# A change to a kernel

A Trainium2 kernel in raw Bass. Each change is traced through the code before it is run; then its result is given, and at the end why.

## The inputs

From the reference program:

~~~python
D_MODEL = 1024
BATCH = 1
SEQ = 1024
DEPTH = 1
POOL_WIDTH = D_MODEL // 2
POOL_GROUPS = 4
POOL_GROUP_DIM = POOL_WIDTH // POOL_GROUPS
POOL_WINDOWS = (2, 4, 8, 16)
N_HEADS = 8
HEAD_DIM = 64
ATTN_WIDTH = N_HEADS * HEAD_DIM
KV_DIM = HEAD_DIM
IDX_HEADS = 8
IDX_DIM = 64
TOPK_MAX = 256
ROPE_THETA = 500000.0
ROT_DIM = HEAD_DIM // 4
Q_BLOCK = 128
EPS = 1e-6
IN_SIZES = (
    POOL_WIDTH,
    POOL_WIDTH,
    ATTN_WIDTH,
    KV_DIM,
    KV_DIM,
    ATTN_WIDTH,
    IDX_HEADS * IDX_DIM,
    IDX_DIM,
    IDX_HEADS,
    D_MODEL,
    D_MODEL,
)
IN_WIDTH = 2 * POOL_WIDTH + 2 * ATTN_WIDTH + 2 * KV_DIM + IDX_HEADS * IDX_DIM + IDX_DIM + IDX_HEADS + 2 * D_MODEL
kernel_name = "hybrid_pool_dsa_gated_block"
_drawn_inputs = setup_inputs
def setup_inputs(seed: int = 0) -> dict:
    key = jax.random.key(seed)
    ks = jax.random.split(key, 16)
    f32 = jnp.float32
    x = jax.random.normal(ks[0], (BATCH, SEQ, D_MODEL), f32)
    c = jax.random.normal(ks[1], (BATCH, D_MODEL), f32)
    offsets = jax.random.randint(ks[2], (BATCH, 1), 0, 1024, dtype=jnp.int32)
    positions = offsets + jnp.arange(SEQ, dtype=jnp.int32)[None, :]
    w_ada = jax.random.normal(ks[3], (DEPTH, D_MODEL, 3 * D_MODEL), f32) * (0.5 * D_MODEL ** -0.5)
    b_ada = jax.random.normal(ks[4], (DEPTH, 3 * D_MODEL), f32) * 0.02
    norm_gain = 1.0 + 0.02 * jax.random.normal(ks[5], (DEPTH, D_MODEL), f32)
    w_in = jax.random.normal(ks[6], (DEPTH, D_MODEL, IN_WIDTH), f32) * D_MODEL ** -0.5
    w_pool_group = jax.random.normal(ks[7], (DEPTH, POOL_GROUPS, POOL_GROUP_DIM, POOL_GROUP_DIM), f32) * POOL_GROUP_DIM ** -0.5
    pool_scale = 1.0 + 0.02 * jax.random.normal(ks[8], (DEPTH, POOL_WIDTH), f32)
    q_norm_gain = 1.0 + 0.02 * jax.random.normal(ks[9], (DEPTH, HEAD_DIM), f32)
    k_norm_gain = 1.0 + 0.02 * jax.random.normal(ks[10], (DEPTH, HEAD_DIM), f32)
    w_branch_a = jax.random.normal(ks[11], (DEPTH, POOL_WIDTH, D_MODEL), f32) * POOL_WIDTH ** -0.5
    w_branch_b = jax.random.normal(ks[12], (DEPTH, ATTN_WIDTH, D_MODEL), f32) * ATTN_WIDTH ** -0.5
    w_out = jax.random.normal(ks[13], (DEPTH, D_MODEL, D_MODEL), f32) * D_MODEL ** -0.5
    return {"x": x, "c": c, "positions": positions, "w_ada": w_ada, "b_ada": b_ada,
            "norm_gain": norm_gain, "w_in": w_in, "w_pool_group": w_pool_group,
            "pool_scale": pool_scale, "q_norm_gain": q_norm_gain, "k_norm_gain": k_norm_gain,
            "w_branch_a": w_branch_a, "w_branch_b": w_branch_b, "w_out": w_out}
def setup_inputs(seed=0):
    import zlib
    import numpy as np
    out = dict(_drawn_inputs(seed))
    spreads = {}
    factors = {'b_ada': 6.435,
     'norm_gain': 8.0,
     'pool_scale': 8.0,
     'q_norm_gain': 8.0,
     'k_norm_gain': 8.0}
    for name, (base, spread) in spreads.items():
        noise = np.random.default_rng([zlib.crc32(name.encode()), seed]).standard_normal(out[name].shape)
        drawn = base * np.exp(spread * noise) if base else spread * noise
        out[name] = __import__('jax').numpy.asarray(drawn.astype(out[name].dtype))
    for name, factor in factors.items():
        out[name] = (out[name] * factor).astype(out[name].dtype)
    return out
~~~

## The kernel

This version passes the check below. Parts that the changes do not touch are left out, as marked.

~~~python
from contextlib import ExitStack
import numpy as np
import concourse.bass as bass
from concourse import mybir
F32, F32R, BF16, I32, U8 = (mybir.dt.float32, mybir.dt.float32r, mybir.dt.bfloat16, mybir.dt.int32, mybir.dt.uint8)
ACT, ALU, AX = mybir.ActivationFunctionType, mybir.AluOpType, mybir.AxisListType
P = 128
D = 1024
L = 1024
NT = L // P
KD = D // P
HALF = 512
H, HD = 8, 64
# ... lines 14 to 17 left out
FREE_BLOCKS = TOPK // P
NSEL = NT - FREE_BLOCKS
# ... lines 20 to 22 left out
CW = 256
# ... lines 24 to 36 left out
def bias_own(b):
    first = score_at(b) if b >= FREE_BLOCKS else score_at(NT) + P * b
    return slice(first, first + keys(b))
def hybrid_layer(nc, x, c, positions, w_ada, b_ada, norm_gain, w_in, w_pool_group, pool_scale,
# ... lines 41 to 44 left out
    def cols(src, first, kt=KD):
# ... lines 46 to 58 left out
    G_ORDER = [("gb", i) for i in range(4)] + [("ga", i) for i in range(4)]
# ... lines 60 to 76 left out
    NG = len(G_ORDER)
# ... lines 78 to 80 left out
    PRODUCTS = 7
    BLOCKS = 8
# ... lines 83 to 89 stand in the diff
    WA_PARTS = [(), (0,), (1, 2), (3,)]
    MASK_T = {49: 2, 50: 3, 52: 4, 53: 5, 55: 6, 56: 7}
# ... lines 92 to 130 left out
    for i in range(2):
        pp_uses += [("ua", i, u) for u in range(4)]
    for i in range(2):
        pp_uses += [("za", i, u) for u in range(4)]
# ... lines 135 to 141 stand in the diff
    pp_bank += [n % 2 for n in range(WA_FIRST)]
    GATE_AT = {2 * n + 28: n for n in range(16)}
# ... lines 144 to 160 left out
    pp_at = {use: n for n, use in enumerate(pp_uses)}
    pp_prev, pp_done, pp_sig = [], [], []
    last_in, na, nv, full = {}, 0, 0, 0
    for n, use in enumerate(pp_uses):
# ... lines 165 to 189 left out
    for use in QI_SINGLE:
# ... lines 191 to 221 left out
    ps_at, ps_done, ps_prev, na, nv = {}, [], [], 0, 0
    for n, (key, who) in enumerate(ps_uses):
        ps_at[key] = n
# ... lines 225 to 230 left out
    with ExitStack() as ctx:
        def alloc(stack, name, shape, dt=F32):
            return stack.enter_context(nc.sbuf_tensor(name, shape, dt))
        def sb(name, shape, dt=F32):
            return alloc(ctx, name, shape, dt)
        def sem(name):
            return ctx.enter_context(nc.semaphore(name))
# ... lines 238 to 255 left out
        w_idx = sb("w_idx", [P, NT, H])
        rope_a, rope_b = sb("rope_a", [P, H, ROT]), sb("rope_b", [P, H, ROT])
        recip_n = sb("recip_n", [P, 16])
# ... lines 259 to 265 stand in the diff
        kT = sb("kT", [P, 2, L], F32R)
        v2 = sb("v2", [P, NT, 2 * HD], F32R)
        w_raw = sb("w_raw", [P, RAW, 4, CW])
        w_hi, w_lo = sb("w_hi", [P, 2, KD, CW], F32R), sb("w_lo", [P, 2, KD, CW], F32R)
# ... lines 270 to 276 left out
        (scale_w, shift_far), (hT_hi, hT_lo), att, (mT_hi, mT_lo) = zone(
            64,
            lambda s: (alloc(s, "scale_w", [P, KD, D]), alloc(s, "shift_far", [P, KD, L])),
            lambda s: (alloc(s, "hT_hi", [P, KD, L], F32R), alloc(s, "hT_lo", [P, KD, L], F32R)),
            lambda s: dict(
                q_row=alloc(s, "q_row", [P, H * HD]), z_row=alloc(s, "z_row", [P, 2, H * HD]),
# ... lines 283 to 329 left out
        def tenants_c(s):
            with ExitStack() as k:
                ua, win = alloc(k, "ua", [P, 2, L]), alloc(k, "win", [P, 2, L])
# ... lines 333 to 338 left out
            with ExitStack() as k:
                z_silu, pooled_0 = alloc(k, "z_silu", [P, 4, HALF]), alloc(k, "pooled_0", [P, 2, L], F32R)
# ... lines 341 to 349 left out
            with ExitStack() as k:
                late_b = alloc(k, "late_b", [P, 4, HALF])
# ... lines 352 to 354 left out
            with ExitStack() as k:
                stage = alloc(k, "stage", [P, 4, HALF])
# ... lines 357 to 368 left out
            with ExitStack() as k:
                w_sum = alloc(k, "w_sum", [P, 3, 4, P])
# ... lines 371 to 385 left out
        pp = [ctx.enter_context(nc.psum_tensor(f"pp{i}", [P, 512], F32)) for i in range(2)]
        pt = [ctx.enter_context(nc.psum_tensor(f"pt{i}", [P, 512], F32)) for i in range(2)]
        ps = [ctx.enter_context(nc.psum_tensor(f"ps{i}", [P, 1024], F32)) for i in range(2)]
# ... lines 389 to 407 left out
        pp_full, pp_free_a, pp_free_v = sem("pp_full"), sem("pp_free_a"), sem("pp_free_v")
        pt_full, pt_free_a, pt_free_v = sem("pt_full"), sem("pt_free_a"), sem("pt_free_v")
        ps_full, ps_free_a, ps_free_v = sem("ps_full"), sem("ps_free_a"), sem("ps_free_v")
# ... lines 411 to 420 left out
        pooled, pooled_hi, ua_used, mix_full = sem("pooled"), sem("pooled_hi"), sem("ua_used"), sem("mix_full")
# ... lines 422 to 429 stand in the diff
        ma_full = sem("ma_full")
        sg_out, sga_in = [sem(f"sg_out{i}") for i in range(G_STAGE)], [sem(f"sga_in{i}") for i in range(4)]
# ... lines 432 to 447 left out
        def wait_done(eng, done, sem_a, sem_v):
            if done[0]:
                eng.wait_ge(sem_a, done[0])
            if done[1]:
                eng.wait_ge(sem_v, done[1])
        def wait_out(eng, n):
# ... lines 454 to 456 left out
            if OUT_HOME[n] == "pp":
                eng.wait_ge(pp_full, pp_sig[pp_at[("out", n)]])
                return pp[0]
            eng.wait_ge(out_full, n + 1)
# ... lines 461 to 479 stand in the diff
                return s3[:, 0, k, :], s3[:, 1, k, :]
            if l < 8:
                return s1[:, 0, k, :], s1[:, 1, k, :]
            return hT_hi[:, k, HALF:L], hT_lo[:, k, HALF:L]
        def sum_temps(k):
# ... lines 485 to 491 stand in the diff
        def x_block(n):
# ... lines 493 to 502 left out
        def _(sp):
# ... lines 504 to 543 left out
            def load_sum(l):
                to, sem_in, _ = sum_slot(l)
                sp.dma_start(to, s_dram[l * P:(l + 1) * P, :]).then_inc(sem_in, 16)
            def store_gated(c, what):
                kind, i = G_ORDER[c]
                m, f = G_OUT[what]
                n = out_number(c, what)
                r = (2 * i + m) * P
                sp.wait_ge(g_gated, n + 1)
                sp.dma_start((sga_dram if kind == "ga" else sgb_dram)[r:r + P, f * HALF:(f + 1) * HALF],
                             stage[:, n % G_STAGE, :]).then_inc(sg_out[n % G_STAGE], 16)
# ... lines 555 to 590 left out
            for i in range(2):
                sp.wait_ge(sum_out[i], 96)
            sp.wait_ge(s_lo, 4)
            for l in range(3):
                load_sum(l)
            for l in range(3, 6):
                sp.wait_ge(s_lo, 4 + l - 2)
# ... lines 598 to 614 stand in the diff
                if chunk == NG - 1:
                    for u in range(4):
                        sp.wait_ge(ya_moved[u], 32)
                    sp.wait_ge(w_lo_done, first_wa)
# ... lines 619 to 625 stand in the diff
            for r in range(3, 6):
# ... lines 627 to 633 stand in the diff
            assert nxt == first_wa + 4
            for i in range(4):
                sp.wait_ge(zb_spilled[i], ZB_SLOTS[i])
            for s in range(G_STAGE):
                sp.wait_ge(sg_out[s], 16 * len(range(s, 4 * NG, G_STAGE)))
            for n in range(3):
                load_sga(n)
            sp.wait_ge(pp_full, PP_HT)
# ... lines 642 to 644 left out
            sp.wait_ge(bias_ready, NSEL + 1)
# ... lines 646 to 699 left out
        def split_piece_hi(act, n):
            hi, _, raw = split_home(n)
            act.wait_ge(raw_in[n % RAW], raw_ready[n])
            nc.scalar.activation(hi, raw, ACT.Copy).then_inc(w_hi_done, 1)
        def split_piece_lo(pool, n):
            hi, lo, raw = split_home(n)
            pool.wait_ge(w_hi_done, hi_through[n])
            nc.gpsimd.tensor_tensor(lo, raw, hi.bitcast(F32), ALU.subtract).then_inc(w_lo_done, 1)
# ... lines 708 to 725 left out
        assert sum(WB_AFTER.values()) == 3 * KA
# ... lines 727 to 735 stand in the diff
        def _(pe):
            def pp_claim(use):
# ... lines 738 to 744 stand in the diff
                    wait_done(pe, pt_done[n - 2], pt_free_a, pt_free_v)
                return pt[n % 2]
            def ps_claim(key):
                n = ps_at[key]
                if ps_prev[n] is not None:
                    wait_done(pe, ps_done[ps_prev[n]], ps_free_a, ps_free_v)
                return ps[ps_bank[n]]
            def product(o, a_hi, a_lo, b_hi, b_lo, first, last):
                nc.tensor.matmul(o, a_hi, b_hi, start=first, stop=False)
                nc.tensor.matmul(o, a_hi, b_lo, start=False, stop=False)
                return nc.tensor.matmul(o, a_lo, b_hi, start=False, stop=last)
            def rows_step(o, t, ci, k, width):
                s, tok = slot(ci), slice(t * P, (t + 1) * P)
                return product(o[:, 0:width], hT_hi[:, k, tok], hT_lo[:, k, tok],
                               w_hi[:, s, k, 0:width], w_lo[:, s, k, 0:width], k == 0, k == KD - 1)
            def pair_step(o, act_hi, act_lo, t, k):
                tok = slice(t * P, (t + 1) * P)
# ... lines 762 to 771 stand in the diff
                pe.wait_ge(y_done, 2 * b + 2)
                o = pt_claim(("yb", b)) if b >= YB_PT else pp_claim(("yb", b))
# ... lines 774 to 1013 left out
            def channel_chunk(kind, i):
                ci = name_of[(kind, i)]
# ... lines 1016 to 1025 stand in the diff
                for m in range(2):
                    g = 2 * i + m
                    for f in range(2):
                        channels(("za", i, 2 * m + f), ci, m, f, hT_hi, hT_lo, KD)
                    pe.wait_ge(pooled_hi, g + 1)
# ... lines 1031 to 1036 stand in the diff
                        product(ps[0][:, tok], wg_hi[:, g, :], wg_lo[:, g, :], own[:, 0, tok], own[:, 1, tok],
                                True, True).then_inc(mix_full, 1)
            def g_side(j, k):
                first, last = slice(0, HALF), slice(HALF, L)
                if j == 0:
                    return hT_hi[:, k, first], hT_lo[:, k, first]
                if j == 1:
                    return s2[:, 0, k, :], s2[:, 1, k, :]
# ... lines 1045 to 1063 stand in the diff
                b = q % BLOCKS
                for k in range(4):
                    if c == 0 and j in S_ORDER:
                        pe.wait_ge(s_lo, S_ORDER[j] + k + 1)
# ... lines 1068 to 1106 left out
            def branch_a(q):
# ... lines 1108 to 1116 left out
                s, tok, ch = slot(ci), slice(f * HALF, (f + 1) * HALF), slice(m * P, (m + 1) * P)
# ... lines 1118 to 1214 left out
            for i, t in WO_ORDER:
# ... lines 1216 to 1224 left out
                tok = slice(t * P, (t + 1) * P)
# ... lines 1226 to 1233 left out
        def _(act):
# ... lines 1235 to 1260 left out
            def ht_hi(n):
                k = n % KD
                act.wait_ge(u_done, n - KD + 1 if n >= KD else KD + n + 1)
                nc.scalar.activation(h_block(hT_hi, n), x_block(n), ACT.Identity, bias=shift[:, k:k + 1],
                                     scale=1.0).then_inc(hT_hi_done, 1)
# ... lines 1266 to 1279 left out
                        x_turned(m)
            for t in range(NT // 2, NT):
# ... lines 1282 to 1288 stand in the diff
                    act.wait_ge(sum_out[0], 96)
                    act.wait_ge(s_lo, 3)
                if g >= 2:
                    act.wait_ge(mix_full, 2 * (g - 1))
                nc.scalar.activation(pooled_in[g % 2][:, 0, :], win[:, 0, :], ACT.Copy).then_inc(pooled_hi, 1)
            def yb_hi(b):
                o = pt_take(("yb", b)) if b >= YB_PT else pp_take(("yb", b))
                nc.scalar.activation(yT_hi[:, :, b * P:(b + 1) * P], o[:].rearrange("p (k q) -> p k q", q=P),
                                     ACT.Copy).then_inc(pt_free_a if b >= YB_PT else pp_free_a, 1)
            def free_key_tiles():
# ... lines 1299 to 1304 left out
                last.then_inc(ps_free_a, 1)
                for t in (0, 1):
                    o = pp_take(("kv", 0, t))
                    nc.scalar.activation(kr[:, t, :], o[:, 0:KR_W], ACT.Copy, scale=rx[:, t:t + 1]).then_inc(pp_free_a, 1)
# ... lines 1309 to 1431 left out
            def counts(k, first=None, last=NT):
                act.wait_ge(cand_ready, k + 1)
                for b in range(COUNT_FROM[k] if first is None else first, last):
                    n = b - FREE_BLOCKS
                    act.drain()
                    done = nc.scalar.activation(ps[1][:, 0:keys(b)], score[:, score_at(b):score_at(b + 1)], ACT.Sign, scale=-1.0,
                                                bias=cand[:, n:n + 1].bitcast(F32), accum_out=cnt_a[:, n:n + 1])
                if last == NT:
                    done.then_inc(counted, 1)
# ... lines 1441 to 1453 left out
            act.wait_ge(rel_used, NSEL * H)
            for s in range(4):
                act.wait_ge(zb_spilled[s], ZB_SLOTS[s])
            def ua_unit(n):
                i, u = n // 4, n % 4
                m, f = UNITS[u]
                g = 2 * i + m
# ... lines 1461 to 1488 stand in the diff
                    act.wait_ge(ya_moved[l - 4], 32)
                nc.scalar.activation(sum_home(l)[0], raw, ACT.Copy).then_inc(s_hi, 1)
            def block_hi(q):
                c, j = divmod(q, PRODUCTS)
                if q >= BLOCKS:
                    product_done(act, q - BLOCKS)
                else:
                    act.wait_ge(pp_full, chunk_done(name_of[("za", q // 4)]))
                if j in (0, 2, 6):
                    n = g_piece[c][j > 0]
# ... lines 1499 to 1506 stand in the diff
                if c:
                    summed(act, c - 1, 2)
                else:
                    act.wait_ge(s_lo, 4 + 4)
# ... lines 1511 to 1571 stand in the diff
            ya_store(7)
            block_hi(4)
            block_hi(5)
            def ya_high(r):
# ... lines 1576 to 1579 left out
                nc.scalar.activation(yT_hi[:, g, f * HALF:(f + 1) * HALF], ya_in[:, r % 3, :], ACT.Copy).then_inc(ya_hi, 1)
            def tie_copy(b):
# ... lines 1582 to 1584 left out
                nc.scalar.activation(eqT[b % 2][:, 0:keys(b)], o[:, 0:keys(b)], ACT.Copy).then_inc(pt_free_a, 1)
            for c in range(NG):
# ... lines 1587 to 1593 stand in the diff
                            gated(c - 1, "12")
# ... lines 1595 to 1601 stand in the diff
                            block_hi(5 + 2 * j)
                    elif q + PRODUCTS < PRODUCTS * NG:
# ... lines 1604 to 1617 left out
                    if (c, j) in G_SEARCH:
# ... lines 1619 to 1625 stand in the diff
            gated(NG - 1, "12")
            tie_copy(MASK_T[PRODUCTS * NG - 1])
            def branch_a_copy(n):
# ... lines 1629 to 1632 left out
                nc.scalar.activation(a_out[:, n % 2, :], o[:], ACT.Copy).then_inc(pp_free_a, 1)
# ... lines 1634 to 1638 left out
            def q_split_hi(b):
# ... lines 1640 to 1642 left out
                nc.scalar.activation(q_stk[:, :, 0:HD], q_row[:].rearrange("p (h d) -> p h d", d=HD),
                                     ACT.Copy).then_inc(stk_hi, 1)
# ... lines 1645 to 1721 left out
        def _(pool):
# ... lines 1723 to 1759 left out
            def ya_rest(n):
                g, f = n // 2, n % 2
                tok = slice(f * HALF, (f + 1) * HALF)
# ... lines 1763 to 1799 left out
            split_chunk_lo(pool, name_of[("ua", 0)])
            split_chunk_lo(pool, name_of[("ua", 1)])
# ... lines 1802 to 1808 stand in the diff
                    pool.wait_ge(pooled, g)
                cur, s, side = ua[:, g % 2, :], 1, 0
                while s < w:
                    nxt = win[:, side, :]
                    gp.tensor_copy(nxt[:, 0:s], cur[:, 0:s])
                    gp.tensor_tensor(nxt[:, s:L], cur[:, s:L], cur[:, 0:L - s], ALU.add)
# ... lines 1815 to 1824 stand in the diff
                gp.tensor_tensor(own[:, 1, :], win[:, 0, :], own[:, 0, :].bitcast(F32), ALU.subtract).then_inc(pooled, 1)
            def block_lo(q):
                c, j = divmod(q, PRODUCTS)
                pool.wait_ge(g_hi, q + 1)
# ... lines 1829 to 1835 stand in the diff
                p0, p1 = (w_raw[:, n % RAW, :, :] for n in g_piece[c])
                for n in g_piece[c]:
                    pool.wait_ge(raw_in[n % RAW], raw_ready[n])
                b11, b12, b21, b22 = p0[:, :, 0:P], p0[:, :, P:CW], p1[:, :, 0:P], p1[:, :, P:CW]
                t3, t2, t1 = (w_sum[:, i, :, :] for i in range(3))
                q = PRODUCTS * c
                gp.tensor_tensor(t3, b22, b12, ALU.subtract).then_inc(w_sum_done, 1)
                pool.drain()
# ... lines 1844 to 1859 stand in the diff
                f, g = r // GROUPS, r % GROUPS
                if r == 0:
                    product_done(pool, PRODUCTS * (NG - 1) + 3)
                pool.wait_ge(ya_hi, r + 1)
                tok = slice(f * HALF, (f + 1) * HALF)
                gp.tensor_tensor(yT_lo[:, g, tok], ya_in[:, r % 3, :], yT_hi[:, g, tok].bitcast(F32), ALU.subtract).then_inc(ya_lo, 1)
# ... lines 1866 to 1871 stand in the diff
                gp.tensor_tensor(t3, hT_hi[:, 4 + k, f0].bitcast(F32), hT_lo[:, 4 + k, f0].bitcast(F32), ALU.add)
                pool.drain()
                gp.tensor_tensor(t1, t0, t1, ALU.add)
                gp.tensor_tensor(t0, t2, t0, ALU.subtract)
                pool.drain()
                gp.tensor_tensor(t2, t1, t2, ALU.subtract)
# ... lines 1878 to 1896 stand in the diff
            for r in range(6):
# ... lines 1898 to 1901 left out
            def q_split_lo(b):
                pool.wait_ge(stk_hi, b + 1)
                gp.tensor_tensor(q_stk[:, :, HD:2 * HD], q_row[:].rearrange("p (h d) -> p h d", d=HD),
                                 q_stk[:, :, 0:HD].bitcast(F32), ALU.subtract).then_inc(stk_lo, 1)
            def gated_a(n):
# ... lines 1907 to 1909 left out
                pool.wait_ge(pp_free_a, pp_done[pp_at[("wa", i, u)]][0])
                pool.wait_ge(sga_in[n % 4], 16 * (n // 4 + 1))
                gp.tensor_tensor(stage[:, n % 4, :], a_out[:, n % 2, :], stage[:, n % 4, :], ALU.mult).then_inc(ma_full, 1)
                pool.wait_ge(ma_full, n + 1)
                pool.dma_start(ma_dram[r:r + P, f * HALF:(f + 1) * HALF], stage[:, n % 4, :]).then_inc(ma_out[n % 4], 16)
# ... lines 1915 to 1957 left out
            for n in range(16):
                i, m, f = UNITS_B[n]
                tok = slice(f * HALF, (f + 1) * HALF)
# ... lines 1961 to 1967 left out
        def _(dve):
# ... lines 1969 to 2033 left out
            v.scalar_tensor_tensor(gmul[:], ps[ps_bank[ps_at["scale"]]][:, 0:KD], 1.0, col[:, 0:KD], ALU.add,
                                   ALU.mult).then_inc(ps_free_v, 1)
# ... lines 2036 to 2216 left out
            def count(first, last, at_least):
# ... lines 2218 to 2225 left out
            def search(k):
                count(0, COUNT_FROM[k] - FREE_BLOCKS, None)
                narrow(k)
# ... lines 2229 to 2263 left out
            def search_take():
                first = min(COUNT_FROM) - FREE_BLOCKS
# ... lines 2266 to 2277 left out
            v.tensor_scalar(cand[:], thr[:], bit_i[:, 0:1], None, ALU.bitwise_xor).then_inc(cand_ready, 1)
            dve.drain()
# ... lines 2280 to 2287 stand in the diff
                v.tensor_tensor(t3, hT_hi[:, 4 + k, f0].bitcast(F32), hT_lo[:, 4 + k, f0].bitcast(F32), ALU.add)
                dve.drain()
                v.tensor_tensor(t1, t0, t1, ALU.add)
                v.tensor_tensor(t0, t2, t0, ALU.subtract)
                dve.drain()
                v.tensor_tensor(t2, t1, t2, ALU.subtract)
                dve.drain()
                v.tensor_tensor(t3, t3, t2, ALU.subtract).then_inc(sum_ready, 1)
            def sum_2_low(k):
                dve.wait_ge(s_hi, k + 1)
                v.tensor_tensor(s2[:, 1, k, :], sum_temps(k)[2], s2[:, 0, k, :].bitcast(F32), ALU.subtract).then_inc(s_lo, 1)
            def sum_low(l):
                hi, lo = sum_home(l)
                dve.wait_ge(s_hi, 4 + l + 1)
                v.tensor_tensor(lo, sum_slot(l)[0], hi.bitcast(F32), ALU.subtract).then_inc(s_lo, 1)
            def branch_y(n):
                g = n // 2
                dve.wait_ge(mix_full, n + 1)
                dve.wait_ge(pp_free_a, pp_done[pp_at[("za", n // 4, n % 4)]][0])
# ... lines 2307 to 2309 left out
            def middle(c, j):
                first, two, three = (parts[:, i, :] for i in range(3))
                if j == 1:
                    dve.drain()
                    dve.wait_ge(pp_free_a, pp_done[pp_at[("g", c, 0)]][0])
                product_done(dve, PRODUCTS * c + j)
                o = g_bank(c, j)
# ... lines 2317 to 2336 stand in the diff
            sums(1)
            sum_2_low(0)
            search(1)
# ... lines 2340 to 2364 stand in the diff
            sum_low(5)
# ... lines 2366 to 2412 left out
                    dve.sem_inc(pt_free_v if OUT_HOME[n] == "pt" else pp_free_v, 1)
# ... lines 2414 to 2424 left out
            for c in range(NG):
# ... lines 2426 to 2441 left out
                if c == NG - 2:
                    search_check()
# ... lines 2444 to 2450 stand in the diff
                if c == NG - 2:
# ... lines 2452 to 2485 left out
            def merge_low(n):
                i, m, f = UNITS_B[n]
                tok = slice(f * HALF, (f + 1) * HALF)
# ... lines 2489 to 2507 left out
                    v.tensor_tensor_reduce(prob[i % 4][:, 0:keys(b)], ps[ps_bank[ps_at[("S", i)]]][:, 0:keys(b)],
                                           bias[:, bias_own(b)], -ATT_SCALE, 3.0e38, ALU.add, ALU.min,
                                           neg_max[:, i % 4:i % 4 + 1]).then_inc(logit_done, 1)
# ... lines 2511 to 2563 left out
~~~

## The check

Each version is built for the chip and then run in the instruction-level simulator with its race detector on. The run must end, and the outputs must be finite and agree with the reference within bounds. A version can fail by a data race, a semaphore race, a deadlock, NaN or inf, wrong values, a read of memory that it has not written, or a refusal by the build. The simulator fills memory that was never written with NaN and refuses most reads of bytes that still belong to an earlier tile.

## Change 1, to the kernel above

~~~diff
--- before.py
+++ after.py
@@ -83,7 +83,7 @@
     G_OUT = {"11": (0, 0), "22": (1, 1), "21": (0, 1), "12": (1, 0)}
     G_STAGE = 3
     def out_number(c, what):
-        return 4 * c + ("11", "22", "21", "12").index(what)
+        return 4 * c + ("11", "21", "22", "12").index(what)
     HEADS = NT * H
     WA_FIRST = 4
     WA_STEP = {4 * (n - WA_FIRST) + 3: n for n in range(WA_FIRST, 16)}
@@ -135,7 +135,8 @@
     for chunk in range(NG):
         pp_uses += [("g", chunk, j) for j in range(PRODUCTS)]
     PP_HT = len(pp_uses)
-    pp_bank = [n % 2 for n in range(PP_HT - NG * PRODUCTS)]
+    pp_bank = [n % 2 for n in range(PP_HT - NG * PRODUCTS - 16)]
+    pp_bank += [n % 4 for n in range(8)] + [n % 2 for n in range(8)]
     for chunk in range(NG):
         pp_bank += [(PRODUCTS * chunk + j) % 4 for j in range(PRODUCTS)]
     pp_uses += [("wa", n // 4, n % 4) for n in range(WA_FIRST)]
@@ -259,7 +260,7 @@
         cnt, thr = sb("cnt", [P, NSEL]), sb("thr", [P, NSEL], I32)
         cnt_a = sb("cnt_a", [P, NSEL])
         negative, above = sb("negative", [P, NSEL], I32), sb("above", [P, 3, NSEL], I32)
-        cand, accept = sb("cand", [P, NSEL], I32), sb("accept", [P, NSEL], I32)
+        cand = sb("cand", [P, NSEL], I32)
         bit_i = sb("bit_i", [P, 35], I32)
         need = sb("need", [P, 2])
         neg_max, row_sum, row_inv = sb("neg_max", [P, 4]), sb("row_sum", [P, 2 * H]), sb("row_inv", [P, 2, 4])
@@ -422,8 +423,9 @@
         ya_hi, ya_lo, ya_done = sem("ya_hi"), sem("ya_lo"), sem("ya_done")
         ya_moved = [sem(f"ya_moved{i}") for i in range(4)]
         sum_ready, sum_2_ready, s_hi, s_lo = sem("sum_ready"), sem("sum_2_ready"), sem("s_hi"), sem("s_lo")
+        win_summed, win_scaled = sem("win_summed"), sem("win_scaled")
         sum_out = [sem(f"sum_out{i}") for i in range(2)]
-        sum_back = [sem(f"sum_back{i}") for i in range(4)]
+        sum_back, sum_late = [sem(f"sum_back{i}") for i in range(3)], sem("sum_late")
         w_sum_done, g_hi, g_lo = sem("w_sum_done"), sem("g_hi"), sem("g_lo")
         g_gated = sem("g_gated")
         cand_ready, counted = sem("cand_ready"), sem("counted")
@@ -461,19 +463,23 @@
             return ps[0][:, HALF:2 * HALF]
         w_hi_blocks = w_hi[:].rearrange("p s k c -> p (s k c)").rearrange("p (b k c) -> p b k c", k=4, c=P)
         w_lo_blocks = w_lo[:].rearrange("p s k c -> p (s k c)").rearrange("p (b k c) -> p b k c", k=4, c=P)
+        accept = pt[0][:, 0:NSEL].bitcast(I32)
         def product_done(eng, q):
             c, j = divmod(q, PRODUCTS)
             eng.wait_ge(pp_full, pp_sig[pp_at[("g", c, j)]])
         def summed(eng, c, j):
             eng.wait_ge(pp_free_v, pp_done[pp_at[("g", c, j)]][1])
+        def pp_home(n):
+            b = pp_bank[n]
+            return pp[b] if b < 2 else ps[0][:, (b - 2) * HALF:(b - 1) * HALF]
         def g_bank(c, j):
             b = pp_bank[pp_at[("g", c, j)]]
             return pp[b][:] if b < 2 else ps[0][:, (b - 2) * HALF:(b - 1) * HALF]
         def sum_slot(l):
             if l < 6:
                 return sum_a[:, l % 3, :], sum_back[l % 3], 16 * (l // 3 + 1)
-            n = l - 6 if l < 10 else l - 8
-            return late_b[:, n, :], sum_back[n], 16 * {6: 3, 7: 3, 8: 3, 9: 1, 10: 4, 11: 2}[l]
+            n = (l - 6) % 4
+            return late_b[:, n, :], sum_late, {6: 64, 10: 96}.get(l)
         def sum_home(l):
             k = l % 4
             if l < 4:
@@ -485,7 +491,7 @@
             if k == 2:
                 return tuple(late_b[:, i, :] for i in range(4))
             first = sum_a if k == 0 else sum_b
-            return first[:, 0, :], first[:, 1, :], first[:, 2, :], z_silu[:, k % 2, :]
+            return first[:, 0, :], first[:, 1, :], first[:, 2, :], z_silu[:, k, :]
         V_POS, V_SIN, V_MEAN, V_RSQRT = 1, 2, 3, 4
         SCALE_PE = (0, 3)
         SHIFT_PE = 3
@@ -598,17 +604,16 @@
                 load_sum(l)
             load_piece(nxt)
             sp.wait_ge(mix_full, 2 * GROUPS)
-            sp.wait_ge(s_lo, 4 + 6)
             for l in range(6, 10):
                 load_sum(l)
             for l in range(10, 12):
-                sp.wait_ge(s_lo, 4 + l - 1)
+                sp.wait_ge(s_lo, 4 + l - 3)
                 load_sum(l)
             load_piece(nxt + 1)
             nxt += 2
             for chunk in range(NG):
                 if chunk:
-                    store_gated(chunk - 1, "21")
+                    store_gated(chunk - 1, "22")
                     store_gated(chunk - 1, "12")
                 load_piece(nxt)
                 nxt += 1
@@ -619,7 +624,7 @@
                     for r in range(3):
                         load_ya(r)
                 store_gated(chunk, "11")
-                store_gated(chunk, "22")
+                store_gated(chunk, "21")
                 if chunk < NG - 1:
                     load_piece(nxt)
                     nxt += 1
@@ -627,7 +632,7 @@
                 load_ya(r)
             sp.wait_ge(q_spilled, 16 * NT)
             load_q(0)
-            store_gated(NG - 1, "21")
+            store_gated(NG - 1, "22")
             for r in range(6, 8):
                 load_ya(r)
             store_gated(NG - 1, "12")
@@ -727,9 +732,9 @@
         Q_STEPS = {b: 1 if b < NT - 1 else 2 for b in range(FREE_BLOCKS, NT)}
         assert sum(Q_STEPS.values()) * H == (len(Q_ORDER) - Q_FIRST) * KD
         COUNT_FROM = [4] * 3 + [5] * 28
-        G_SEARCH = {(0, 4): 14, (6, 0): 30}
+        G_SEARCH = {}
         for n in range(15):
-            G_SEARCH[1 + n // 3, 2 * (n % 3)] = 15 + n
+            G_SEARCH[1 + n // 3, 2 * (n % 3)] = 16 + n
         NORM_TILE = {2: 0, 3: 1, 6: 2, 7: 3}
         NORM_LATE = range(len(NORM_TILE), NT)
         @block.tensor
@@ -738,7 +743,7 @@
                 n = pp_at[use]
                 if pp_prev[n] is not None:
                     wait_done(pe, pp_done[pp_prev[n]], pp_free_a, pp_free_v)
-                return pp[pp_bank[n]]
+                return pp_home(n)
             def pt_claim(key):
                 n = pt_at[key]
                 if n >= 2:
@@ -762,10 +767,10 @@
                 return product(o[:], act_hi[:, k, tok], act_lo[:, k, tok], w_hi[:, :, k, :], w_lo[:, :, k, :],
                                k == 0, k == KD - 1)
             def channels(use, ci, m, f, act_hi, act_lo, kt):
-                o = pp_claim(use)
+                o = pp_claim(use)[:, 0:HALF]
                 s, tok, ch = slot(ci), slice(f * HALF, (f + 1) * HALF), slice(m * P, (m + 1) * P)
                 for k in range(kt):
-                    last = product(o[:], w_hi[:, s, k, ch], w_lo[:, s, k, ch], act_hi[:, k, tok], act_lo[:, k, tok],
+                    last = product(o, w_hi[:, s, k, ch], w_lo[:, s, k, ch], act_hi[:, k, tok], act_lo[:, k, tok],
                                    k == 0, k == kt - 1)
                 last.then_inc(pp_full, 1)
             def yb_transposes(b):
@@ -1016,10 +1021,10 @@
                 pe.wait_ge(w_lo_done, pieces_through[ci])
                 for u, (m, f) in enumerate(UNITS):
                     channels((kind, i, u), ci, m, f, hT_hi, hT_lo, KD)
+            pe.wait_ge(ps_free_a, ps_done[ps_at[("idx", NT - 1, H - 1)]][0])
             for i in range(2):
                 channel_chunk("ua", i)
             pe.wait_ge(wg_lo_done, 1)
-            pe.wait_ge(ps_free_a, ps_done[ps_at[("idx", NT - 1, H - 1)]][0])
             for i in range(2):
                 ci = name_of[("za", i)]
                 pe.wait_ge(w_lo_done, pieces_through[ci])
@@ -1031,6 +1036,8 @@
                     pe.wait_ge(pooled, g + 1)
                     if g:
                         pe.wait_ge(ya_done, 2 * g)
+                    else:
+                        pe.wait_ge(pp_free_a, pp_done[pp_at[("ua", 1, 3)]][0])
                     own = pooled_in[g % 2]
                     for f in range(2):
                         tok = slice(f * HALF, (f + 1) * HALF)
@@ -1045,19 +1052,18 @@
                 if j == 2:
                     return hT_hi[:, 4 + k, first], hT_lo[:, 4 + k, first]
                 if j == 3:
+                    return hT_hi[:, 4 + k, last], hT_lo[:, 4 + k, last]
+                if j == 4:
                     return s3[:, 0, k, :], s3[:, 1, k, :]
-                if j == 4:
+                if j == 5:
                     return s1[:, 0, k, :], s1[:, 1, k, :]
-                if j == 5:
-                    return hT_hi[:, 4 + k, last], hT_lo[:, 4 + k, last]
                 return hT_hi[:, k, last], hT_lo[:, k, last]
-            S_ORDER = {1: 0, 3: 4, 4: 8, 6: 12}
+            S_ORDER = {1: 0, 4: 4, 5: 8, 6: 12}
             def gate_product(c, j):
                 q = PRODUCTS * c + j
                 n = pp_at[("g", c, j)]
-                if pp_prev[n] is not None:
-                    wait_done(pe, pp_done[pp_prev[n]], pp_free_a, pp_free_v)
-                else:
+                wait_done(pe, pp_done[pp_prev[n]], pp_free_a, pp_free_v)
+                if c == 0 and pp_bank[n] >= 2:
                     pe.wait_ge(ya_done, 2 * GROUPS)
                 o = g_bank(c, j)
                 pe.wait_ge(g_lo, q + 1)
@@ -1282,7 +1288,11 @@
                 square(t)
             def pp_take(use):
                 act.wait_ge(pp_full, pp_sig[pp_at[use]])
-                return pp[pp_bank[pp_at[use]]]
+                return pp_home(pp_at[use])
+            def window_scale(g):
+                w, side = 2 << g, g % 2
+                act.wait_ge(win_summed, g + 1)
+                nc.scalar.activation(win[:, 1 - side, w:L], win[:, side, w:L], ACT.Copy, scale=1.0 / w).then_inc(win_scaled, 1)
             def pooled_round(g):
                 act.wait_ge(ua_used, g + 1)
                 if g == 1:
@@ -1461,28 +1471,31 @@
                 if g >= 2:
                     act.wait_ge(ua_used, g - 1)
                 o = pp_take(("ua", i, u))
-                nc.scalar.activation(ua[:, g % 2, f * HALF:(f + 1) * HALF], o[:], ACT.Copy).then_inc(pp_free_a, 1)
+                nc.scalar.activation(ua[:, g % 2, f * HALF:(f + 1) * HALF], o[:, 0:HALF], ACT.Copy).then_inc(pp_free_a, 1)
             def za_unit(n):
                 o = pp_take(("za", n // 4, n % 4))
                 if n >= 4:
                     act.wait_ge(ya_moved[n % 4], 16)
+                elif n != 2:
+                    act.wait_ge(sum_out[n % 2], 96)
                 nc.scalar.activation(z_silu[:, n % 4, :], o[:], ACT.Silu).then_inc(pp_free_a, 1)
             def ya_store(n):
                 g, f = n // 2, n % 2
                 act.wait_ge(ya_done, n + 1)
                 act.dma_start(ya_dram[g * P:(g + 1) * P, f * HALF:(f + 1) * HALF], z_silu[:, n % 4, :]).then_inc(ya_moved[n % 4], 16)
             def sums_out(k):
-                if k == 2:
-                    act.wait_ge(sum_2_ready, 1)
+                if k >= 2:
+                    act.wait_ge(sum_2_ready, k - 1)
                 else:
-                    act.wait_ge(sum_ready, min(k + 1, 3))
+                    act.wait_ge(sum_ready, k + 1)
                 t0, t1, t2, t3 = sum_temps(k)
                 nc.scalar.activation(s2[:, 0, k, :], t2, ACT.Copy).then_inc(s_hi, 1)
                 for l, t in ((k, t0), (4 + k, t1), (8 + k, t3)):
                     act.dma_start(s_dram[l * P:(l + 1) * P, :], t).then_inc(sum_out[k % 2], 16)
             def sum_high(l):
                 raw, sem_in, count = sum_slot(l)
-                act.wait_ge(sem_in, count)
+                if count:
+                    act.wait_ge(sem_in, count)
                 if l == 0:
                     act.wait_ge(pooled, GROUPS)
                 if 4 <= l < 8:
@@ -1499,8 +1512,8 @@
                     act.wait_ge(raw_in[n % RAW], raw_ready[n])
                     raw = w_raw[:, n % RAW, :, (j == 6) * P:(j == 6) * P + P]
                 else:
-                    act.wait_ge(w_sum_done, 4 * c + {1: 2, 3: 1, 4: 3, 5: 4}[j])
-                    raw = w_sum[:, {1: 1, 3: 0, 4: 2, 5: 0}[j], :, :]
+                    act.wait_ge(w_sum_done, 4 * c + {1: 2, 3: 3, 4: 1, 5: 4}[j])
+                    raw = w_sum[:, {1: 1, 3: 1, 4: 0, 5: 2}[j], :, :]
                 nc.scalar.activation(w_hi_blocks[:, q % BLOCKS, :, :], raw, ACT.Copy).then_inc(g_hi, 1)
             def first_part(c):
                 product_done(act, PRODUCTS * c)
@@ -1511,61 +1524,64 @@
                 nc.scalar.activation(parts[:, 0, :], g_bank(c, 0), ACT.Copy).then_inc(pp_free_a, 1)
             def gated(c, what):
                 to = stage[:, out_number(c, what) % G_STAGE, :]
-                summed(act, c, {"11": 2, "22": 4, "21": 5, "12": 6}[what])
+                summed(act, c, {"11": 2, "21": 4, "22": 5, "12": 6}[what])
                 nc.scalar.activation(to, to, ACT.Sigmoid).then_inc(g_gated, 1)
             sums_out(0)
+            counts(1)
             ua_unit(0)
-            counts(1)
             ua_unit(1)
             sums_out(1)
+            ua_unit(2)
             counts(2)
-            ua_unit(2)
             sums_out(2)
+            window_scale(0)
+            ua_unit(3)
             counts(3)
-            ua_unit(3)
+            pooled_round(0)
             split_chunk_hi(act, name_of[("za", 0)])
-            pooled_round(0)
+            ua_unit(4)
             counts(4)
-            ua_unit(4)
             ua_unit(5)
             sums_out(3)
             counts(5)
+            counts(6)
+            window_scale(1)
             ua_unit(6)
-            counts(6)
+            counts(7)
             ua_unit(7)
             split_chunk_hi(act, name_of[("za", 1)])
             pooled_round(1)
-            counts(7)
-            for i in range(2):
-                act.wait_ge(sum_out[i], 96)
-            act.wait_ge(s_lo, 4)
+            counts(8)
             za_unit(0)
-            counts(8)
             za_unit(1)
+            window_scale(2)
             counts(9)
+            za_unit(2)
+            counts(10)
             pooled_round(2)
-            za_unit(2)
             ya_store(0)
             ya_store(1)
-            counts(10)
             za_unit(3)
             counts(11)
+            za_unit(4)
             ya_store(2)
             ya_store(3)
-            za_unit(4)
             counts(12)
+            window_scale(3)
             za_unit(5)
             pooled_round(3)
             counts(13)
             ya_store(4)
             ya_store(5)
+            za_unit(6)
+            counts(14)
+            for q in range(4):
+                block_hi(q)
             for l in range(3):
                 sum_high(l)
-            za_unit(6)
-            for q in range(4):
-                block_hi(q)
+            za_unit(7)
+            counts(15)
             sum_high(3)
-            za_unit(7)
             sum_high(4)
             sum_high(5)
             ya_store(6)
@@ -1587,7 +1603,7 @@
                 for j in range(PRODUCTS):
                     q = PRODUCTS * c + j
                     if j == 0 and c:
-                        gated(c - 1, "21")
+                        gated(c - 1, "22")
                     if j == 1:
                         first_part(c)
                         if c:
@@ -1595,7 +1611,7 @@
                     if j == 3:
                         gated(c, "11")
                     if j == 6:
-                        gated(c, "22")
+                        gated(c, "21")
                     if c == 0 and j < 3:
                         if j:
                             block_hi(4 + 2 * j)
@@ -1619,7 +1635,7 @@
                         counts(G_SEARCH[c, j])
             split_chunk_hi(act, chunks_wa + 1)
             ya_high(4)
-            gated(NG - 1, "21")
+            gated(NG - 1, "22")
             ya_high(5)
             ya_high(6)
             ya_high(7)
@@ -1802,7 +1818,7 @@
             pool.wait_ge(q_spilled, 16 * NT)
             for s in range(4):
                 pool.wait_ge(zb_spilled[s], ZB_SLOTS[s])
-            def window_mean(g):
+            def window_sum(g):
                 w = 2 << g
                 pool.wait_ge(pp_free_a, pp_at[("ua", g // 2, 2 * (g % 2) + 1)] + 1)
                 if g:
@@ -1815,10 +1831,11 @@
                     pool.drain()
                     cur, s, side = nxt, 2 * s, 1 - side
                 other = win[:, side, :]
-                gp.tensor_scalar(other[:, w:L], cur[:, w:L], 1.0 / w, None, ALU.mult)
-                gp.tensor_tensor(other[:, 0:w], cur[:, 0:w], recip_n[:, 0:w], ALU.mult)
-                pool.drain()
-                gp.tensor_tensor(win[:, 0, :], other, ua[:, g % 2, :], ALU.subtract).then_inc(ua_used, 1)
+                gp.tensor_tensor(other[:, 0:w], cur[:, 0:w], recip_n[:, 0:w], ALU.mult).then_inc(win_summed, 1)
+            def window_rest(g):
+                pool.wait_ge(win_summed, g + 1)
+                pool.wait_ge(win_scaled, g + 1)
+                gp.tensor_tensor(win[:, 0, :], win[:, (g + 1) % 2, :], ua[:, g % 2, :], ALU.subtract).then_inc(ua_used, 1)
             def pooled_low(g):
                 pool.wait_ge(pooled_hi, g + 1)
                 own = pooled_in[g % 2]
@@ -1829,7 +1846,7 @@
                 if j in (0, 2, 6):
                     raw = w_raw[:, g_piece[c][j > 0] % RAW, :, (j == 6) * P:(j == 6) * P + P]
                 else:
-                    raw = w_sum[:, {1: 1, 3: 0, 4: 2, 5: 0}[j], :, :]
+                    raw = w_sum[:, {1: 1, 3: 1, 4: 0, 5: 2}[j], :, :]
                 gp.tensor_tensor(w_lo_blocks[:, q % BLOCKS, :, :], raw, w_hi_blocks[:, q % BLOCKS, :, :].bitcast(F32),
                                  ALU.subtract).then_inc(g_lo, 1)
             def weight_sums(c):
@@ -1844,16 +1861,13 @@
                 gp.tensor_tensor(t2, t3, b11, ALU.add).then_inc(w_sum_done, 1)
                 block_lo(q)
                 block_lo(q + 1)
+                pool.drain()
+                gp.tensor_tensor(t2, b21, t2, ALU.subtract).then_inc(w_sum_done, 1)
                 gp.tensor_tensor(t1, b12, b11, ALU.subtract).then_inc(w_sum_done, 1)
-                pool.wait_ge(w_sum_done, 4 * c + 3)
+                pool.wait_ge(w_sum_done, 4 * c + 4)
                 pool.sem_inc(w_lo_done, 1)
-                block_lo(q + 2)
-                block_lo(q + 3)
-                pool.drain()
-                gp.tensor_tensor(t3, b21, t2, ALU.subtract).then_inc(w_sum_done, 1)
-                block_lo(q + 4)
-                block_lo(q + 5)
-                block_lo(q + 6)
+                for j in range(2, PRODUCTS):
+                    block_lo(q + j)
                 pool.wait_ge(g_lo, q + 7)
                 pool.sem_inc(w_lo_done, 1)
             def ya_low(r):
@@ -1866,6 +1880,9 @@
             def sums(k):
                 t0, t1, t2, t3 = sum_temps(k)
                 f0, f1 = slice(0, HALF), slice(HALF, L)
+                if k == 3:
+                    pool.wait_ge(sum_out[1], 48)
+                    pool.wait_ge(s_lo, 2)
                 gp.tensor_tensor(t0, hT_hi[:, k, f1].bitcast(F32), hT_lo[:, k, f1].bitcast(F32), ALU.add)
                 gp.tensor_tensor(t1, hT_hi[:, 4 + k, f1].bitcast(F32), hT_lo[:, 4 + k, f1].bitcast(F32), ALU.add)
                 gp.tensor_tensor(t2, hT_hi[:, k, f0].bitcast(F32), hT_lo[:, k, f0].bitcast(F32), ALU.add)
@@ -1878,19 +1895,23 @@
                 pool.drain()
                 gp.tensor_tensor(t3, t3, t2, ALU.subtract).then_inc(sum_2_ready, 1)
             sums(2)
-            window_mean(0)
+            window_sum(0)
+            window_rest(0)
+            sums(3)
+            pooled_low(0)
+            window_sum(1)
             split_chunk_lo(pool, name_of[("za", 0)])
-            pooled_low(0)
-            window_mean(1)
+            window_rest(1)
             pooled_low(1)
-            window_mean(2)
+            window_sum(2)
             split_chunk_lo(pool, name_of[("za", 1)])
+            window_rest(2)
             pooled_low(2)
-            window_mean(3)
+            window_sum(3)
+            window_rest(3)
             pooled_low(3)
             pool.wait_ge(s_lo, 4)
-            for i in range(2):
-                pool.wait_ge(sum_out[i], 96)
+            pool.wait_ge(sum_out[1], 96)
             for c in range(NG):
                 weight_sums(c)
             split_chunk_lo(pool, chunks_wa)
@@ -2280,8 +2301,6 @@
             def sums(k):
                 t0, t1, t2, t3 = sum_temps(k)
                 f0, f1 = slice(0, HALF), slice(HALF, L)
-                if k == 3:
-                    dve.wait_ge(sum_out[1], 48)
                 v.tensor_tensor(t0, hT_hi[:, k, f1].bitcast(F32), hT_lo[:, k, f1].bitcast(F32), ALU.add)
                 v.tensor_tensor(t1, hT_hi[:, 4 + k, f1].bitcast(F32), hT_lo[:, 4 + k, f1].bitcast(F32), ALU.add)
                 v.tensor_tensor(t2, hT_hi[:, k, f0].bitcast(F32), hT_lo[:, k, f0].bitcast(F32), ALU.add)
@@ -2317,20 +2336,21 @@
                 if j == 1:
                     v.tensor_tensor(two, o, first, ALU.add).then_inc(pp_free_v, 1)
                     return
-                if j == 3:
+                if j == 4:
                     dve.drain()
-                    v.tensor_tensor(three, o, two, ALU.add).then_inc(pp_free_v, 1)
-                    return
-                if j == 4:
+                    v.tensor_tensor(three, o, two, ALU.add)
+                    dve.drain()
+                    o = g_bank(c, 3)
+                if j == 5:
                     v.tensor_tensor(two, o, two, ALU.add)
                     dve.drain()
-                what = {2: "11", 4: "22", 5: "21", 6: "12"}[j]
+                what = {2: "11", 4: "21", 5: "22", 6: "12"}[j]
                 n = out_number(c, what)
                 if n >= G_STAGE:
                     dve.wait_ge(sg_out[n % G_STAGE], 16 * (n // G_STAGE))
                 else:
                     dve.drain()
-                v.tensor_tensor(stage[:, n % G_STAGE, :], o, first if j == 2 else two if j == 6 else three, ALU.add).then_inc(pp_free_v, 1)
+                v.tensor_tensor(stage[:, n % G_STAGE, :], o, first if j == 2 else two if j == 6 else three, ALU.add).then_inc(pp_free_v, 2 if j == 4 else 1)
             dve.wait_ge(q_spilled, 16 * NT)
             sums(0)
             search(0)
@@ -2340,25 +2360,27 @@
             sum_2_low(1)
             search(2)
             sum_2_low(2)
-            search(3)
-            sums(3)
-            search(4)
+            for k in range(3, 6):
+                search(k)
             sum_2_low(3)
-            for k in range(5, 9):
+            for k in range(6, 9):
                 search(k)
             branch_y(0)
             branch_y(1)
             search(9)
             search(10)
+            search(11)
             branch_y(2)
             branch_y(3)
-            search(11)
             search(12)
+            search(13)
             branch_y(4)
             branch_y(5)
-            search(13)
-            for l in range(4):
+            search(14)
+            for l in range(3):
                 sum_low(l)
+            search(15)
+            sum_low(3)
             branch_y(6)
             branch_y(7)
             sum_low(4)
@@ -2444,7 +2466,6 @@
                 if c == NG - 1:
                     mask_end(3)
                     mask_begin(5)
-                middle(c, 3)
                 if c == 0:
                     for l in range(10, 12):
                         sum_low(l)
~~~

### Trace

**Step 1. Inventory.**
- `out_number`: order becomes 11, 21, 22, 12; this sets the slots of `stage`.
- `pp_bank`: the 8 "ua" uses go on banks n % 4, so `ps[0]` is used too; "za" stays on n % 2.
- `accept`: leaves SBUF and becomes `pt[0][:, 0:NSEL]` as int32.
- Semaphores: adds `win_summed`, `win_scaled`, `sum_late`; `sum_back` shrinks to 3.
- `pp_home` is new; `sum_slot` remaps l ≥ 6; `sum_temps(3)` takes `z_silu[3]`.
- SP: one `s_lo` wait goes, another is lowered; stores are reordered.
- `G_SEARCH`: searches 16 to 30.
- PE: the idx wait moves up; the first mix waits on ua(1,3); operands of products 3, 4, 5 rotate.
- ACT: `window_scale`, `za_unit` waits, `sums_out`, `sum_high`, weight selectors, new order.
- Pool: the window is split, `weight_sums` is reordered, `sums(3)` arrives.
- DVE: `sums(3)` leaves, `middle(c, 3)` merges into `middle(c, 4)`, searches are reordered.

**Step 2. Do the seven products still recombine?** Old pairs were s3 with t3 at j=3, s1 with t1 at j=4, and `hT[4+k, last]` with b21−t2 at j=5. New j=3 is `hT[4+k, last]` with `w_sum[1]`, j=4 is s3 with `w_sum[0]` (t3), and j=5 is s1 with `w_sum[2]` (t1). `gp.tensor_tensor(t2, b21, t2, ALU.subtract)` makes `w_sum[1]` the third sum. In `middle`, j=4 forms three = P4 + two and then 21 = P3 + three; j=5 forms two += P5 and 22 = P5 + three; j=6 gives P6 + two. These are the old four results.

**Step 3. Is t2 overwritten while a reader remains?** `block_lo(q + 1)` waits `g_hi` ≥ q+2, so ACT's `block_hi(q + 1)` has read t2. Pool's own read is followed by `pool.drain()`. The counts are t3=1, t2=2, new t2=3, t1=4, and ACT waits `{1: 2, 3: 3, 4: 1, 5: 4}`. The piece release waits 4c+4, after the sums that read p0. The next chunk rewrites t3 only after `g_lo` ≥ q+7.

**Step 4. Accounting when j=3 is not freed alone.** Bank q % 4 holds (c,3) and (c,4) apart. The last instruction increments `pp_free_v` by 2, so thresholds X+1 and X+2 are both reached after both reads. `product_done` for j=4 comes after product 3, since matmuls complete in program order. Product q=7 takes bank 3, previously (0,3); it needs only `middle(0, 4)`, whose product 4 is already issued. No cycle. Each DVE instruction has one PSUM input, and the drain makes `three` visible before it is read.

**Step 5. Stage slots.** For c=0 the numbers are 11→0, 21→1, 22→2, 12→3 (slot 0, after `sg_out[0]` ≥ 16). For c=7 they are 28 to 31. ACT gates in order 11, 21, 22, 12, and SP stores in that order, so `g_gated` ≥ n+1 names the right tile. `summed` uses 2, 4, 5, 6, matching `middle`.

**Step 6. `ps[0]` as a home of "ua".** Units 2, 3, 6, 7 use its two halves, each one bank. PE now waits for idx (NT−1, H−1) before `channel_chunk`. Unit 6 waits for unit 2's release through `pp_prev`. The mix for g=0 writes both halves after `pp_free_a` reaches ua(1,3). Gates (0,2) and (0,3) wait `ya_done` ≥ 8. `counts` writes `ps[1]` only. A PSUM bank conflict is excluded here.

**Step 7. Window split.** For g=0 the sum ends in `win[0]`; ACT scales into `win[1]`, columns 2:1024, and Pool fills 0:2. For g=1 the sum ends in `win[1]` and the output is `win[0]`. At g=3, w=16, side 1 again. The formula `win[:, (g + 1) % 2, :]` agrees. A drain precedes `win_summed`, and `window_rest` waits on both semaphores. Reuse of `win` waits `pooled` ≥ g. Scaling by 1/w is exact.

**Step 8. Sums.** Pool `sums(3)` writes `sum_b` after `sum_out[1]` ≥ 48 (the stores of k=1) and `s_lo` ≥ 2 (the low part of k=1). `sums_out(2)` and `(3)` wait `sum_2_ready` 1 and 2. `z_silu[0]`, `[1]`, `[3]` are rewritten by `za_unit` only after `sum_out` ≥ 96; `[2]` was no temporary. Of the two `sum_out` semaphores only `sum_out[1]` guards `weight_sums` directly now, but `pooled_round(1)` had waited `sum_out[0]` ≥ 96, and `pooled_low(1)` follows it.

**Step 9. Can `sum_late` be met by other increments?** Loads 6 to 9 reach 64 together. Load 10 needs `s_lo` ≥ 11, that is `sum_low(6)`, which follows ACT's wait for 64. It reuses slot 0, which held l=6. Load 11 needs 12 and reuses slot 1. The wait for 96 needs all six. Sharing the semaphore is safe since only full totals are awaited.

**Step 10. Deadlock on the reordered queues.**
- Start: counts(1) needs search(0); sums_out(1) needs DVE sums(1), which is next. counts(3) needs search(2), which needs counts(2).
- `sum_2_low(3)` comes after search(5) and needs sums_out(3), which precedes counts(5). Pool's sums(3) needs window_rest(0), hence window_scale(0), earlier on ACT.
- Middle: ua_unit(6) needs `ua_used` ≥ 2; window_scale(1) stands before it. branch_y(0) follows search(8), whose counts(8) precedes za_unit(0). ya_store(2) needs branch_y(3), after search(11); counts(11) is already issued.
- End: ya_store(5) needs search(13), counts(13) precedes it. counts(15) needs search(14) only. sum_low(0..2) stand before search(15), and sum_high(0..2) precede counts(15).

**Step 11. block_hi(0..3) now precedes sum_high(0..2): does a piece load wait behind the sums?** SP's later load waits `s_lo` ≥ 7. Counting back from `assert nxt == first_wa + 4`, two loads plus 15 in the loop put that load at the fourth gate piece, if the gates hold 16 pieces. Chunk 0's two pieces were loaded before. block_hi(3) needs `w_sum_done` 3, reached after g_hi 2. This holds.

**Step 12. Searches.** Counts 1 to 15 occur once each on ACT and 0 to 15 on DVE; `G_SEARCH` gives 16 to 30, ending at (5, 4), before `search_check` at c=6. The DVE lines that consume it are left out.

**Step 13. `accept` in PSUM.** A 4-byte type at an aligned start is a legal VectorE write, and one PSUM input is legal. The printed mask transposes begin at product 49, after the searches. The lines of `narrow` and of other `pt` claims are left out; two PSUM inputs would be a fault, but none is printed.

**Step 14. Weighing.** No printed line leads to a failure. The riskiest new access is PE writing "ua" into `ps[0]`, closed by the moved idx wait and the `pp_free_a` wait before the first mix. The remaining doubt is `accept` in `pt[0]`, whose users are unseen. The forecast is that the version should pass.

Verdict before the run: it passes the check (chance of passing: 80 in 100).

### Result

The version failed with a data race.

~~~text
RaceCondition: Single-core race (core 0)
WRITE(stage) without proper synchronization with prior op WRITE(late_b) that updates sum_late to 80, but this WRITE only waited on sum_late >= 64. The prior op is SDMA packets on HWDGE queue of SP (qSPDynamicHW) engines 0,1,2,3,4,5,6,7,8,9,10,11,12,13,14,15 (#64 on engine 0).
Prior Instruction I-147 :  SP DMACopy wait:S[s_lo]>=11 out=[dt.float32@late_b_set:[[2048, 128], [1, 512]]] in=[dt.float32@s_spill_set+655360:[[512, 128], [1, 512]]] queue=qSPDynamicHW mode=Copy oob_is_err=True cce_op=AluOpType.bypass single_packet=False ant_dge_precooked=True  update:S[sum_late]+=16
Current Instruction I-9446 : DVE TensorTensor out=[dt.float32@stage_set:[[2048, 128], [1, 512]]] in=[dt.float32@ps0_set:[[1024, 128], [1, 512]], dt.float32@parts_set:[[1536, 128], [1, 512]]] op=AluOpType.add  update:S[pp_free_v]++1
~~~

## Trying a fix

I-147 is the SP load whose source offset 655360 is 10 * 128 * 512, so l = 10. It waits `s_lo` >= 11 and raises `sum_late` to 80. I-9446 is DVE's `middle(0, 2)`: first half of `ps0`, first part of `parts`, tile 0 of `stage`. It is ordered only after 64. `stage` evidently shares the bytes of `late_b`. Formerly loads 10 and 11 took slots 2 and 3, leaving 0 and 1 for the early products; `n = (l - 6) % 4` puts them in 0 and 1, while DVE issues `sum_low(10)` only after `middle(0, 2)`. Step 9 checked the earlier sum in the slot, not the later tenant. This repair goes back to slots 2 and 3 of the old map, whose readers are `sum_low(8)` and `sum_low(9)`, hence `s_lo` 13 and 14. Delaying `middle(0, 2)` would rearrange more. Slot 1 gets the same cure.

~~~diff
--- before.py
+++ after.py
@@ -479,5 +479,5 @@
             if l < 6:
                 return sum_a[:, l % 3, :], sum_back[l % 3], 16 * (l // 3 + 1)
-            n = (l - 6) % 4
+            n = l - 6 if l < 10 else l - 8
             return late_b[:, n, :], sum_late, {6: 64, 10: 96}.get(l)
         def sum_home(l):
@@ -608,5 +608,5 @@
                 load_sum(l)
             for l in range(10, 12):
-                sp.wait_ge(s_lo, 4 + l - 3)
+                sp.wait_ge(s_lo, 4 + l - 1)
                 load_sum(l)
             load_piece(nxt + 1)
~~~

Tiles 0 and 1 of `stage` no longer meet loads 10 and 11; tile 2 is first written by `middle(0, 5)`, after `sum_low(10)` and `sum_low(11)`. `sum_late` still gives 64 and 96, because load 10 follows the wait for 64. The later `s_lo` waits delay the following piece load, but the passing version had the same 13 and 14. The main remaining risk is a hidden second fault, likely around `accept` in `pt[0]` or the moved searches. Chance of passing: 82 in 100.

The patched version failed with a data race.

~~~text
RaceCondition: Single-core race (core 0)
WRITE(yT_lo) without proper synchronization with prior op READ(s3) which is PE instruction #2388, but this WRITE is only synchronized with PE instructions through #2385.
Prior Instruction I-3267 :  PE Matmult out=[dt.float32@pp1_set:[[512, 128], [1, 512]]] in=[dt.float32r@s3_set:[[4096, 128], [1, 512]], dt.float32r@w_lo_set+2560:[[4096, 128], [1, 128]]] start_tensor_calc=False stop_tensor_calc=False tile_size=(128, 128) tile_position=(0, 0) 
Current Instruction I-8201 :  PL TensorTensor wait:S[ya_hi]>=1 out=[dt.float32r@yT_lo_set:[[4096, 128], [1, 512]]] in=[dt.float32@ya_in_set:[[1536, 128], [1, 512]], dt.float32@yT_hi_set:[[4096, 128], [1, 512]]] op=AluOpType.subtract  update:S[ya_lo]++1
~~~

### A second try, on top of the first

The run got past the first race: the `stage` fault is gone, and another that it hid now shows. I-8201 is Pool's `ya_low(0)`, writing `yT_lo` over bytes that `s3` held. I-3267 reads `s3` into `pp1` with weights at 2560 = 5 * 512, block 5: product 53, that is (7, 4), bank 53 % 4 = 1. PE instruction #2388 is its third matmul; Pool is ordered only through #2385, before the first matmul of product 53. `ya_low` waits for `PRODUCTS * (NG - 1) + 3`, where `s3` used to be read last. The change moved `s3` in `g_side` from j = 3 to j = 4 and left this wait. It has to name product 53; that one wait at r = 0 serves every later `ya_low`. The other printed product waits do not depend on the place of `s3` or `s1`.

~~~diff
--- before.py
+++ after.py
@@ -1874,5 +1874,5 @@
                 f, g = r // GROUPS, r % GROUPS
                 if r == 0:
-                    product_done(pool, PRODUCTS * (NG - 1) + 3)
+                    product_done(pool, PRODUCTS * (NG - 1) + 4)
                 pool.wait_ge(ya_hi, r + 1)
                 tok = slice(f * HALF, (f + 1) * HALF)
~~~

Once product 53 is done, every read of `s3` is over before `yT_lo` is written. Pool has by then finished all `weight_sums`, so product 53 needs nothing behind this wait there. SP already issues `load_ya(3)` only after the store of "21", which needs product 53, so no new cycle is seen. The remaining risk is an unprinted wait still counting on the old product order, perhaps for whatever follows `s1`, or a fault around `accept` in `pt[0]`. Chance of passing: 80 in 100.

The patched version passed the check.

The run confirms both patches together: the two reported races are gone and the version passes; the patched version was not run on a chip. The patch cures. It gives up two lines of the change, the slot map and the lower `s_lo` waits, so loads 10 and 11 and the piece load behind them again wait for 13 and 14. "DVE issues `sum_low(10)` only after `middle(0, 2)`" rests on left-out lines, and so does the place of `middle(0, 5)`. The first message bears out the former: behind `sum_low(10)` DVE would have inherited ACT's wait for 96.

## Why change 1 failed

A write to bytes that change tenant must be ordered after every access of the earlier tenant to those bytes; a wait that covers only earlier loads of the same buffer does not do it. The rule is the race detector's requirement. The Trainium skill's DMA page agrees that only the full semaphore count shows that the data has landed. Before the change the slot map kept loads 10 and 11 off tile 0 of `stage`.

The second fault falls under the same rule: the first write of the new tenant must wait for the last product that reads the old one, so that wait moves when the operand does.

A chip could be harmed by the first fault (not run): either the load overwrites the gate tile, or `sum_low(10)` reads the gate tile as raw sums.

The trace in hindsight. Step 9 stopped short. It checked only whether `late_b` slots were free of earlier loads: "It reuses slot 0, which held l=6." Who takes the slot next was never asked. Step 5 followed `stage` slots without asking who held those bytes before, and step 14 then named the wrong riskiest access; its "No printed line leads to a failure" is false. Step 2 followed the rotation of the products but not the wait in `ya_low` that it affects. The first message does not report it; the run of the first try does.

The printed code pointed to both. The two buffers are allocated in successive `with ExitStack() as k` scopes of `tenants_c`; with lines left out there, only the message settles that they share bytes. The diff prints the old slot map beside the new one. `out_number(0, "11")` is 0. For the second fault, `ya_low` names its product by number, while the diff of `g_side` moves the operands between those numbers; that `yT_lo` takes the bytes of `s3` became plain only from the message.

Step 10 has a slip: it says that `ya_store(2)` needs `branch_y(3)`. The wait is for `ya_done` ≥ 3, which is `branch_y(2)` if each `branch_y` raises it once, in a line left out. Both follow `search(11)`, so nothing turns on it.

To carry over. When a change renumbers the slots of a buffer whose bytes pass to a later tenant, compute the old and new slot of the last loads and compare them with the first slots that the next tenant writes. Check that the writer is ordered after those very loads and after every read of what they brought. When a change reorders products, find every wait that names a product by number and check which operand it protects.
